# Placement of the GpSimd compressed-probability stacking copies in the last group of the NSA layer

A Trainium2 kernel in raw Bass, reviewed for correctness before it was run.

## The reference

~~~python
import jax
import jax.numpy as jnp
from jax import lax
import numpy as np
D_MODEL = 2048
BATCH = 1
SEQ = 256
DEPTH = 2
N_HEADS = 32
HEAD_DIM = 64
SWA_KV_HEADS = 4
SWA_WINDOW = 128
Q_BLOCK = 128
NSA_KV_HEADS = 4
CMP_LEN = 32
CMP_STRIDE = 16
CMP_HIDDEN = 512
SEL_LEN = 64
SEL_TOPK = 16
NSA_WINDOW = 512
D_FF = 5632
CONV_WIDTH = 3
RMS_EPS = 1e-6
MASK_VALUE = -1e30
FORCE_VALUE = 1e30
N_MIXERS = 2
N_SWA_LAYERS = (DEPTH + 1) // 2
N_NSA_LAYERS = DEPTH // 2
SWA_IN = N_HEADS * HEAD_DIM + 2 * SWA_KV_HEADS * HEAD_DIM
NSA_IN = N_HEADS * HEAD_DIM + 6 * NSA_KV_HEADS * HEAD_DIM + 3 * N_HEADS
F32 = jnp.float32
kernel_name = 'hybrid_swa_sink_nsa_convffn'
def rmsnorm(x, g):
    xf = x.astype(F32)
    y = xf * lax.rsqrt(jnp.mean(xf * xf, axis=-1, keepdims=True) + RMS_EPS)
    return (y * g.astype(F32)).astype(x.dtype)
def alibi_slopes(n):
    return jnp.exp2(-8.0 * jnp.arange(1, n + 1, dtype=F32) / n)
def masked_softmax(s, valid):
    s = jnp.where(valid, s, MASK_VALUE)
    m = jnp.max(s, axis=-1, keepdims=True)
    e = jnp.where(valid, jnp.exp(s - m), 0.0)
    return e / jnp.maximum(jnp.sum(e, axis=-1, keepdims=True), 1e-30)
def swa_sink_attention(h, w_in, b_in, sinks, w_o, b_o):
    B, S, _ = h.shape
    G = N_HEADS // SWA_KV_HEADS
    nb = S // Q_BLOCK
    proj = h @ w_in + b_in
    q, k, v = jnp.split(proj, [N_HEADS * HEAD_DIM, (N_HEADS + SWA_KV_HEADS) * HEAD_DIM], axis=-1)
    q = q.reshape(B, nb, Q_BLOCK, SWA_KV_HEADS, G, HEAD_DIM).astype(F32) * HEAD_DIM ** -0.5
    k = k.reshape(B, nb, Q_BLOCK, SWA_KV_HEADS, HEAD_DIM).astype(F32)
    v = v.reshape(B, nb, Q_BLOCK, SWA_KV_HEADS, HEAD_DIM).astype(F32)
    def with_prev(t):
        prev = jnp.pad(t[:, :-1], ((0, 0), (1, 0), (0, 0), (0, 0), (0, 0)))
        return jnp.concatenate([prev, t], axis=2)
    kk, vv = with_prev(k), with_prev(v)
    s = jnp.einsum('bnqkgd,bnskd->bnkgqs', q, kk)
    dist = Q_BLOCK + jnp.arange(Q_BLOCK)[:, None] - jnp.arange(2 * Q_BLOCK)[None, :]
    band = (dist >= 0) & (dist < SWA_WINDOW)
    key_pos = jnp.arange(nb)[:, None] * Q_BLOCK - Q_BLOCK + jnp.arange(2 * Q_BLOCK)[None, :]
    valid = band[None] & (key_pos >= 0)[:, None, :]
    slopes = alibi_slopes(N_HEADS).reshape(SWA_KV_HEADS, G)
    s = s - slopes[:, :, None, None] * dist.astype(F32)
    s = jnp.where(valid[:, None, None], s, MASK_VALUE)
    sink = sinks.astype(F32).reshape(SWA_KV_HEADS, G)[:, :, None]
    m = jnp.maximum(jnp.max(s, axis=-1), sink)
    e = jnp.exp(s - m[..., None])
    p = e / (jnp.sum(e, axis=-1, keepdims=True) + jnp.exp(sink - m)[..., None])
    o = jnp.einsum('bnkgqs,bnskd->bnqkgd', p, vv).reshape(B, S, N_HEADS * HEAD_DIM).astype(h.dtype)
    return o @ w_o + b_o
def compress_blocks(kv, pe, w1, b1, w2, b2):
    B, S, G, Dh = kv.shape
    n_cmp = (S - CMP_LEN) // CMP_STRIDE + 1
    idx = jnp.arange(n_cmp)[:, None] * CMP_STRIDE + jnp.arange(CMP_LEN)[None, :]
    blk = kv[:, idx] + pe[None, None, :, None, :]
    blk = blk.transpose(0, 1, 3, 2, 4).reshape(B, n_cmp, G, CMP_LEN * Dh)
    return jax.nn.gelu(blk @ w1 + b1) @ w2 + b2
def cmp_sel_overlap(S):
    n_cmp = (S - CMP_LEN) // CMP_STRIDE + 1
    cs = np.arange(n_cmp) * CMP_STRIDE
    ss = np.arange(S // SEL_LEN) * SEL_LEN
    ov = (cs[:, None] < ss[None, :] + SEL_LEN) & (cs[:, None] + CMP_LEN > ss[None, :])
    return jnp.asarray(ov.astype(np.float32))
def nsa_attention(h, w_in, cmp_pe, cmp_w1, cmp_b1, cmp_w2, cmp_b2, w_o):
    B, S, _ = h.shape
    G = NSA_KV_HEADS
    R = N_HEADS // G
    HD = N_HEADS * HEAD_DIM
    KD = G * HEAD_DIM
    proj = h @ w_in
    splits = [HD + i * KD for i in range(7)]
    q, kc, vc, ks, vs, kw, vw, gate = jnp.split(proj, splits, axis=-1)
    q = q.reshape(B, S, G, R, HEAD_DIM).astype(F32) * HEAD_DIM ** -0.5
    def to_kv(t):
        return t.reshape(B, S, G, HEAD_DIM)
    k_cmp = compress_blocks(to_kv(kc), cmp_pe[0], cmp_w1[0], cmp_b1[0], cmp_w2[0], cmp_b2[0]).astype(F32)
    v_cmp = compress_blocks(to_kv(vc), cmp_pe[1], cmp_w1[1], cmp_b1[1], cmp_w2[1], cmp_b2[1]).astype(F32)
    n_cmp = k_cmp.shape[1]
    cmp_end = jnp.arange(n_cmp) * CMP_STRIDE + CMP_LEN - 1
    overlap = cmp_sel_overlap(S)
    n_sel = S // SEL_LEN
    topk = min(SEL_TOPK, n_sel)
    k_sel = to_kv(ks).astype(F32).reshape(B, n_sel, SEL_LEN, G, HEAD_DIM).transpose(0, 3, 1, 2, 4)
    v_sel = to_kv(vs).astype(F32).reshape(B, n_sel, SEL_LEN, G, HEAD_DIM).transpose(0, 3, 1, 2, 4)
    pad = ((0, 0), (NSA_WINDOW, 0), (0, 0), (0, 0))
    k_win = jnp.pad(to_kv(kw).astype(F32), pad)
    v_win = jnp.pad(to_kv(vw).astype(F32), pad)
    gates = jax.nn.sigmoid(gate.astype(F32)).reshape(B, S, G, R, 3)
    slopes = alibi_slopes(N_HEADS).reshape(G, R)
    bi = jnp.arange(B)[:, None, None, None]
    gi = jnp.arange(G)[None, :, None, None]
    sel_ids = jnp.arange(n_sel)
    sel_off = jnp.arange(SEL_LEN)
    win_off = jnp.arange(Q_BLOCK + NSA_WINDOW)
    q_idx = jnp.arange(Q_BLOCK)
    def query_block(c):
        t0 = c * Q_BLOCK
        t = t0 + q_idx
        qc = lax.dynamic_slice_in_dim(q, t0, Q_BLOCK, axis=1)
        gc = lax.dynamic_slice_in_dim(gates, t0, Q_BLOCK, axis=1)
        d_cmp = t[:, None] - cmp_end[None, :]
        s = jnp.einsum('bqgrd,bngd->bgrqn', qc, k_cmp) - slopes[:, :, None, None] * d_cmp.astype(F32)
        p_cmp = masked_softmax(s, d_cmp >= 0)
        o_cmp = jnp.einsum('bgrqn,bngd->bqgrd', p_cmp, v_cmp)
        imp = jnp.einsum('bgrqn,nj->bgqj', p_cmp, overlap)
        cur = t // SEL_LEN
        causal = sel_ids[None, :] <= cur[:, None]
        forced = (sel_ids[None, :] == 0) | (sel_ids[None, :] == cur[:, None]) | (sel_ids[None, :] == cur[:, None] - 1)
        score = jnp.where(forced, FORCE_VALUE, jnp.where(causal, imp, MASK_VALUE))
        _, top = lax.top_k(score, topk)
        kg = k_sel[bi, gi, top].reshape(B, G, Q_BLOCK, topk * SEL_LEN, HEAD_DIM)
        vg = v_sel[bi, gi, top].reshape(B, G, Q_BLOCK, topk * SEL_LEN, HEAD_DIM)
        pos = (top[..., None] * SEL_LEN + sel_off).reshape(B, G, Q_BLOCK, topk * SEL_LEN)
        blk_ok = jnp.repeat(top <= cur[None, None, :, None], SEL_LEN, axis=-1)
        d_sel = t[None, None, :, None] - pos
        valid_sel = (d_sel >= 0) & blk_ok
        s = jnp.einsum('bqgrd,bgqsd->bgrqs', qc, kg) - slopes[None, :, :, None, None] * d_sel[:, :, None].astype(F32)
        p = masked_softmax(s, valid_sel[:, :, None])
        o_sel = jnp.einsum('bgrqs,bgqsd->bqgrd', p, vg)
        kwc = lax.dynamic_slice_in_dim(k_win, t0, Q_BLOCK + NSA_WINDOW, axis=1)
        vwc = lax.dynamic_slice_in_dim(v_win, t0, Q_BLOCK + NSA_WINDOW, axis=1)
        d_win = q_idx[:, None] + NSA_WINDOW - win_off[None, :]
        key_pos = t0 - NSA_WINDOW + win_off
        valid_win = (d_win >= 0) & (d_win < NSA_WINDOW) & (key_pos >= 0)[None, :]
        s = jnp.einsum('bqgrd,bsgd->bgrqs', qc, kwc) - slopes[:, :, None, None] * d_win.astype(F32)
        p = masked_softmax(s, valid_win)
        o_win = jnp.einsum('bgrqs,bsgd->bqgrd', p, vwc)
        o = gc[..., 0:1] * o_cmp + gc[..., 1:2] * o_sel + gc[..., 2:3] * o_win
        return o.reshape(B, Q_BLOCK, HD)
    out = lax.map(query_block, jnp.arange(S // Q_BLOCK))
    out = out.transpose(1, 0, 2, 3).reshape(B, S, HD).astype(h.dtype)
    return out @ w_o
def causal_dwconv(a, w, b):
    S = a.shape[1]
    ap = jnp.pad(a, ((0, 0), (CONV_WIDTH - 1, 0), (0, 0)))
    y = b + ap[:, 0:S] * w[0]
    for kk in range(1, CONV_WIDTH):
        y = y + ap[:, kk:kk + S] * w[kk]
    return y
def conv_ffn(h, w_gate, w_up, conv_w, conv_b, w_down):
    a = causal_dwconv(h @ w_gate, conv_w, conv_b)
    return (jax.nn.silu(a) * (h @ w_up)) @ w_down
def setup_inputs(seed: int = 0) -> dict:
    key = jax.random.key(seed)
    ks = iter(jax.random.split(key, 32))
    def rnd(shape, scale):
        return jax.random.normal(next(ks), shape, jnp.float32) * scale
    HD = N_HEADS * HEAD_DIM
    return {
        'x': rnd((BATCH, SEQ, D_MODEL), 1.0),
        'norm_g': 1.0 + rnd((DEPTH, 4, D_MODEL), 0.02),
        'swa_w_in': rnd((N_SWA_LAYERS, D_MODEL, SWA_IN), D_MODEL ** -0.5),
        'swa_b_in': rnd((N_SWA_LAYERS, SWA_IN), 0.02),
        'swa_sinks': rnd((N_SWA_LAYERS, N_HEADS), 0.5),
        'swa_w_o': rnd((N_SWA_LAYERS, HD, D_MODEL), HD ** -0.5),
        'swa_b_o': rnd((N_SWA_LAYERS, D_MODEL), 0.02),
        'nsa_w_in': rnd((N_NSA_LAYERS, D_MODEL, NSA_IN), D_MODEL ** -0.5),
        'nsa_cmp_pe': rnd((N_NSA_LAYERS, 2, CMP_LEN, HEAD_DIM), 0.1),
        'nsa_cmp_w1': rnd((N_NSA_LAYERS, 2, CMP_LEN * HEAD_DIM, CMP_HIDDEN), (CMP_LEN * HEAD_DIM) ** -0.5),
        'nsa_cmp_b1': rnd((N_NSA_LAYERS, 2, CMP_HIDDEN), 0.02),
        'nsa_cmp_w2': rnd((N_NSA_LAYERS, 2, CMP_HIDDEN, HEAD_DIM), CMP_HIDDEN ** -0.5),
        'nsa_cmp_b2': rnd((N_NSA_LAYERS, 2, HEAD_DIM), 0.02),
        'nsa_w_o': rnd((N_NSA_LAYERS, HD, D_MODEL), HD ** -0.5),
        'ffn_w_gate': rnd((DEPTH, D_MODEL, D_FF), D_MODEL ** -0.5),
        'ffn_w_up': rnd((DEPTH, D_MODEL, D_FF), D_MODEL ** -0.5),
        'ffn_conv_w': rnd((DEPTH, CONV_WIDTH, D_FF), CONV_WIDTH ** -0.5),
        'ffn_conv_b': rnd((DEPTH, D_FF), 0.02),
        'ffn_w_down': rnd((DEPTH, D_FF, D_MODEL), D_FF ** -0.5),
    }
def reference(x, norm_g, swa_w_in, swa_b_in, swa_sinks, swa_w_o, swa_b_o,
              nsa_w_in, nsa_cmp_pe, nsa_cmp_w1, nsa_cmp_b1, nsa_cmp_w2, nsa_cmp_b2, nsa_w_o,
              ffn_w_gate, ffn_w_up, ffn_conv_w, ffn_conv_b, ffn_w_down):
    for i in range(DEPTH):
        g = norm_g[i]
        h = rmsnorm(x, g[0])
        j = i // N_MIXERS
        if i % N_MIXERS == 0:
            mix = swa_sink_attention(h, swa_w_in[j], swa_b_in[j], swa_sinks[j], swa_w_o[j], swa_b_o[j])
        else:
            mix = nsa_attention(h, nsa_w_in[j], nsa_cmp_pe[j], nsa_cmp_w1[j], nsa_cmp_b1[j],
                                nsa_cmp_w2[j], nsa_cmp_b2[j], nsa_w_o[j])
        x = x + rmsnorm(mix, g[1])
        h = rmsnorm(x, g[2])
        x = x + rmsnorm(conv_ffn(h, ffn_w_gate[i], ffn_w_up[i], ffn_conv_w[i], ffn_conv_b[i], ffn_w_down[i]), g[3])
    return x
_drawn_inputs = setup_inputs
def setup_inputs(seed=0):
    import zlib
    import numpy as np
    out = dict(_drawn_inputs(seed))
    spreads = {}
    factors = {'nsa_cmp_b1': 6.862, 'nsa_cmp_b2': 4.131, 'ffn_conv_b': 3.557}
    for name, (base, spread) in spreads.items():
        noise = np.random.default_rng([zlib.crc32(name.encode()), seed]).standard_normal(out[name].shape)
        drawn = base * np.exp(spread * noise) if base else spread * noise
        out[name] = jnp.asarray(drawn.astype(out[name].dtype))
    for name, factor in factors.items():
        out[name] = (out[name] * factor).astype(out[name].dtype)
    return out
~~~

## The kernel before

This version passed the check below.

Parts that the change does not touch are left out, as marked.

~~~python
from contextlib import ExitStack
import numpy as np
import concourse.bass as bass
from concourse import mybir
F32 = mybir.dt.float32
F32R = mybir.dt.float32r
ALU = mybir.AluOpType
ACT = mybir.ActivationFunctionType
P = 128
S = 256
D = 2048
F = 5632
HD = 64
NH = 32
GROUPS = 4
HPG = NH // GROUPS
KT = D // P
FT = F // P
UNIT = 512
UT = UNIT // P
NF = F // UNIT
CK = 2
CW = CK * UNIT
RING = 4
CH = KT // CK
CHF = FT // CK
FC = CK * P
WINDOW = 128
CMP_LEN, CMP_STRIDE = 32, 16
NC = (S - CMP_LEN) // CMP_STRIDE + 1
EPS = 1e-6
FAR = 1e30
NO_KEY = 1e20
CAUSAL = S // 2 * 3
TT = S // P
NP = 16
KV0, Q0, O0, FF0, DN0 = 0, 1, 5, 9, 31
KC1, KS1, KW1, WK1, WV1, Q1, O1, FF1, DN1 = 35, 36, 37, 38, 39, 40, 44, 48, 70
UNITS = 74
MIXED = [(KS1, c) for c in range(4)] + [(u, c + d) for c in range(4) for u, d in ((KS1, 4), (WK1, 0))]
MIXED += [(u, c + d) for c in range(4) for u, d in ((KW1, 0), (WK1, 4))]
MIXED += [v for c in range(4) for v in ((KW1, c + 4), (WV1, 2 * c), (WV1, 2 * c + 1))]
MIXED += [(Q1, c) for c in range(8)]
TURNED_SUMS = 2
X_BANKS = 3
BLOCKS = 16
LAG = 2
FIRST_SLOT = 3
COMPRESSED, COMPRESSED_TURNED = -1, -2
LAST_SLOT = 47
PAIR_ORDER = [(0, c) for c in range(5)] + [(1, 0), (0, 5)] + [(1, c) for c in range(1, 6)] + [(0, 6), (0, 7), (1, 6), (1, 7)]
IDLE_PRODUCTS = (4, 3)
PAIR_ROWS = 2 * NP
STACK_ROWS = 3 * PAIR_ROWS
STACK_AFTER = {3: (0,), 5: (1,), 7: (2, 3)}
BLOCK_SPLITS = (8, 10, 12, 14)
FIRST_PRODUCTS = 10
OUT_PARTS = [(0, 4, 2), (4, 8, 4), (8, 12, 6), (12, 14, 7), (14, 15, 8), (15, 16, 9)]
def first_chunk(u):
    longer = min(max(u - DN0, 0), 4) + min(max(u - DN1, 0), 4)
    return CH * u + (CHF - CH) * longer
CHUNKS = first_chunk(UNITS)
MIXED_AT = first_chunk(KS1)
def used_up(u, c=CH - 1):
    return MIXED_AT + MIXED.index((u, c)) + 1
def freed_by(u, c=CH - 1):
    return MIXED.index((u, c)) + RING
def end_of(u):
    return first_chunk(u) + 14 if u in (O0, O1) else first_chunk(u + 1)
def halves_before(u):
    without = [b for base in (O0, DN0, O1, DN1) for b in range(base, base + 4)]
    without += [b for base in (Q0, Q1) for b in range(base, base + GROUPS)]
    without += [KS1, KW1, WK1, WV1]
    return UT * sum(v not in without for v in range(u))
def attention_items(layer):
    if layer == 0:
        return [(i, "swa") for i in range(HPG)]
    return [(0, "cmp")] + [(2 * p + h, k) for p in range(HPG // 2) for k in ("sel", "win") for h in range(2)]
def attention_pairs(layer):
    if layer == 0:
        return [(2 * n, 2 * n + 1) for n in range(HPG // 2)]
    return [(0,)] + [(2 * n + 1, 2 * n + 2) for n in range(HPG)]
def pair_steps():
    per, slots = len(attention_pairs(0)), CH * UT
    last = (GROUPS - 1) * per
    final = 2 * (per + LAG + 1) - 1
    at = [[[] for _ in range(slots)] for _ in range(GROUPS - 1)] + [[[] for _ in range(LAST_SLOT + 1)]]
    for k in range(2 * (GROUPS * per + LAG + 1)):
        m, h = divmod(k, 2)
        if m < last:
            slot = FIRST_SLOT + k * slots // (2 * per)
        else:
            slot = (GROUPS - 1) * slots + FIRST_SLOT + (k - 2 * last) * (LAST_SLOT - FIRST_SLOT) // final
        host = min(slot // slots, GROUPS - 1)
        at[host][slot - host * slots].append((m, h))
    return at
def block_steps():
    unit = CH * UT
    at = [unit * g + o for g in range(GROUPS - 1) for o in (8, 16, 24, 32)]
    at += [unit * (GROUPS - 1) + o for o in (8, 14, 20, 26, 32, 40)]
    scored = [(0, 2, 4, 6)] * 12 + [(0, 1, 3, 4)] * 4 + [(0, 2, 4, 6)] * 2
    turned = [(1, 3, 5, 7)] * 12 + [(1, 2, 4, 5)] * 4 + [(1, 3, 5, 7)] * 2
    scoring, raising, turning = [[[[] for _ in range(unit)] for _ in range(GROUPS - 1)] + [[[] for _ in range(LAST_SLOT + 1)]]
                                 for _ in range(3)]
    def put(where, slot, what):
        host = min(slot // unit, GROUPS - 1)
        where[host][slot - host * unit].append(what)
    for b in range(BLOCKS + 2):
        if b % 4 == 0 and b < BLOCKS:
            put(scoring, at[b] - 5, (b, COMPRESSED))
            put(scoring, at[b] - 2, (b, COMPRESSED_TURNED))
        if b % 4 == 1 and b < BLOCKS:
            put(turning, at[b], (b - 1, COMPRESSED))
        for k in range(4):
            put(scoring, at[b] + scored[b][k], (b, k))
            if b < BLOCKS:
                put(raising, at[b] + turned[b][k], (b, k))
            if 1 <= b <= BLOCKS:
                put(turning, at[b] + turned[b][k], (b - 1, k))
    return scoring, raising, turning
def block_pairs(b):
    first = (2 * HPG // 2 + 1) * (b // 4) + 1 + 2 * (b % 4)
    return (first, first + 1)
def compressed_pair(b):
    return (2 * HPG // 2 + 1) * (b // 4)
def block_of(layer, m):
    if layer == 0:
        return divmod(m, 2)
    g, r = divmod(m, 2 * HPG // 2 + 1)
    return 4 * g + (r - 1) // 2, (r - 1) % 2
def build_program(nc, x, gains, stream, b_in, b_o, sinks, conv, pe, b1, w2, b2k, b2v, w_gates, out):
    with ExitStack() as ctx:
        def sb(name, shape, dt=F32, c=ctx):
            return c.enter_context(nc.sbuf_tensor(name, [P] + shape if isinstance(shape, list) else shape, dt))
        def sem(name):
            return ctx.enter_context(nc.semaphore(name))
        sets = [ctx.enter_context(nc.psum_tensor(f"set{i}", [P, UT, 512], F32)) for i in range(2)]
        ps_scores = [[sets[1][:, 0, :], sets[1][:, 1, :]], [sets[0][:, 2, :], sets[0][:, 3, :]]]
        ps_turned = sets[1][:, 2, :]
        ps_o = sets[1][:, 3, :]
        norm_banks = [sets[0], sets[1], sets[0], sets[1], sets[1]]
        raw = sb("raw", [RING, CW])
        whi = sb("whi", [RING, CW], F32R)
        wlo = sb("wlo", [RING, CW], F32R)
        x_sb = sb("x_sb", [CH, TT, FC])
        with ExitStack() as c:
            half = sb("half", [2, UT, S], F32, c)
        with ExitStack() as c:
            turned = sb("turned", [2, 2, CAUSAL], F32, c)
            vc_g = sb("vc_g", [GROUPS, 2, HD], F32R, c)
        sb("hold_half", [2 * UT * S])
        ones = sb("ones", [P])
        ident = sb("ident", [P])
        fold = sb("fold", [HD])
        diag = sb("diag", [TT, P])
        rnorm = sb("rnorm", [S])
        g_sb = sb("g_sb", [8, KT])
        post_sb = sb("post_sb", [5, KT])
        post_rows = sb("post_rows", [P])
        conv_sb = sb("conv_sb", [2, NF, 4 * UT])
        b_in_sb = sb("b_in_sb", [20])
        b_q = sb("b_q", [16])
        sq_x = sb("sq_x", [TT, 4])
        sq_y = sb("sq_y", [TT, 4])
        sq_total = sb("sq_total", [TT])
        y_part = sb("y_part", [TT])
        root = sb("root", [TT])
        r_token = sb("r_token", [TT])
        sinks_sb = sb("sinks_sb", [NH])
        neg_sinks = sb("neg_sinks", [NH])
        b1_sb = sb("b1_sb", [2, UT])
        b2k_sb = sb("b2k_sb", [1])
        b2v_sb = sb("b2v_sb", [HD])
        pe_sb = sb("pe_sb", [2, CMP_LEN])
        eps = sb("eps", [1])
        spare = sb("spare", [1])
        with ExitStack() as c:
            hs = sb("hs", [KT, 2 * S], F32R, c)
        with ExitStack() as c:
            bo_rows = sb("bo_rows", [D], F32, c)
            gain_rows = sb("gain_rows", [D], F32, c)
            y = sb("y", [CH, TT, FC], F32, c)
        sb("hold_h", [KT * 2 * S], F32R)
        with ExitStack() as c:
            hid = sb("hid", [FT, 2 * S], F32R, c)
            gate_in = sb("gate_in", [UT, S + 2], F32, c)
            gate = sb("gate", [UT, S], F32, c)
            cw = sb("cw", [UT, 4], F32, c)
        with ExitStack() as c:
            sb("under_squares", [FT, 2 * S], F32, c)
            unread = sb("unread", [TT, UNIT], F32, c)
        with ExitStack() as c:
            out_f = sb("out_f", [KT, S], F32, c)
        with ExitStack() as c:
            with ExitStack() as c2:
                xT = sb("xT", [KT, S], F32, c2)
# ... lines 197 to 253 left out
        rows = nc.dram_tensor("rows", [5, D], F32, kind="Internal").ap()
# ... lines 255 to 300 left out
        N_CONST = 9
# ... lines 302 to 309 left out
        def h_before(n):
            return CH * n
        def group_pair(layer, m):
            return divmod(m, len(attention_pairs(layer)))
        def pair_heads(layer, m):
            return attention_pairs(layer)[group_pair(layer, m)[1]]
        def pair_item(layer, m):
            return attention_items(layer)[pair_heads(layer, m)[0]]
        def item(layer, m, h):
            g, n = group_pair(layer, m)
            return items_before(layer, g) + attention_pairs(layer)[n][h]
        def items_through(layer, m):
            return item(layer, m, -1) + 1
        def scaled_item(layer, m, h):
            g, n = group_pair(layer, m)
            return item(layer, m, h) if layer == 0 else item(layer, m, h) - (g + 1)
        def bias_made(layer, g, i, kind):
# ... lines 327 to 336 left out
        PAIRS = [GROUPS * len(attention_pairs(layer)) for layer in range(2)]
# ... lines 338 to 396 left out
            fetch_run(first_chunk(O1 + 2), CHUNKS)
            for lo, hi, copies in OUT_PARTS:
                sp.wait_ge(out_ready, copies)
                sp.dma_start(out[:, lo:hi], out_f[:, lo:hi]).then_inc(out_done, 16)
            sp.wait_ge(out_done, 16 * len(OUT_PARTS))
        @block.gpsimd
        def _(pool):
            nc.gpsimd.memset(ones[:], 1.0).then_inc(filled, 1)
            nc.gpsimd.memset(eps[:], EPS).then_inc(filled, 1)
            nc.gpsimd.memset(ident[:], 0.0).then_inc(filled, 1)
            pool.wait_ge(filled, 3)
            nc.gpsimd.affine_select(out=ident[:], in_=ident[:], compare_op=ALU.not_equal, fill=1.0, base=0,
                                    pattern=[[-1, P]], channel_multiplier=1).then_inc(filled, 1)
            pool.wait_ge(filled, 4)
            nc.gpsimd.tensor_tensor(fold[:], ident[:, 0:HD], ident[:, HD:P], ALU.add).then_inc(filled, 1)
            pool_sem = [0]
            made = sem("made")
            def step(ins):
                pool_sem[0] += 1
                ins.then_inc(made, 1)
                pool.wait_ge(made, pool_sem[0])
            def causal(t, window):
                step(nc.gpsimd.affine_select(out=t[:, 0:P], in_=t[:, 0:P], compare_op=ALU.is_ge, fill=FAR,
                                             base=0, pattern=[[-1, P]], channel_multiplier=1))
                last = nc.gpsimd.affine_select(out=t[:, P:], in_=t[:, P:], compare_op=ALU.is_ge, fill=FAR,
                                               base=P, pattern=[[-1, S]], channel_multiplier=1)
                if window:
                    step(last)
                    last = nc.gpsimd.affine_select(out=t[:, P:], in_=t[:, P:], compare_op=ALU.is_ge, fill=FAR,
                                                   base=WINDOW - 1 - P, pattern=[[1, S]], channel_multiplier=-1)
                return last
            def bias_tables(layer):
                step(nc.gpsimd.iota(dist[:, 0:P], pattern=[[-1, P]], base=0, channel_multiplier=1,
                                    allow_small_or_imprecise_dtypes=True))
                step(nc.gpsimd.iota(dist[:, P:], pattern=[[-1, S]], base=P, channel_multiplier=1,
                                    allow_small_or_imprecise_dtypes=True))
                for i in range(HPG):
                    slope = float(np.exp2(np.float32(-8.0 * (i + 1) / NH)))
                    step(nc.gpsimd.tensor_scalar(bias[:, i, :], dist[:], slope, 1.0, ALU.mult, ALU.mult))
                    causal(bias[:, i, :], layer == 0).then_inc(bias_ready, 1)
                if layer == 1:
                    step(nc.gpsimd.iota(dist[:, 0:2 * NP].rearrange("p (t n) -> p t n", t=TT),
                                        pattern=[[P, TT], [-CMP_STRIDE, NP]], base=1 - CMP_LEN, channel_multiplier=1,
                                        allow_small_or_imprecise_dtypes=True))
                    for i in range(HPG):
                        slope = float(np.exp2(np.float32(-8.0 * (i + 1) / NH)))
                        step(nc.gpsimd.tensor_scalar(bias_c[:, :, i, :], dist[:, 0:2 * NP].rearrange("p (t n) -> p t n", t=TT),
                                                     slope, 1.0, ALU.mult, ALU.mult))
                    nc.gpsimd.affine_select(out=bias_c[:], in_=bias_c[:], compare_op=ALU.is_ge, fill=FAR, base=1 - CMP_LEN,
                                            pattern=[[P, TT], [0, HPG], [-CMP_STRIDE, NP]],
                                            channel_multiplier=1).then_inc(bias_ready, 1)
                    step(nc.gpsimd.memset(kc_all[:], 0.0))
                    step(nc.gpsimd.memset(repeat[:], 0.0))
                    for g in range(GROUPS):
                        step(nc.gpsimd.tensor_copy(repeat[0:GROUPS * NC, g, :, 0:NC],
                                                   ident[0:GROUPS * NC, g * NC:(g + 1) * NC].unsqueeze(1).to_broadcast(
                                                       [GROUPS * NC, HPG, NC])))
                    step(nc.gpsimd.memset(own_head[:], 1.0))
                    step(nc.gpsimd.affine_select(out=own_head[:], in_=own_head[:], compare_op=ALU.is_ge, fill=0.0, base=0,
                                                 pattern=[[-NP, HPG]], channel_multiplier=1))
                    step(nc.gpsimd.affine_select(out=own_head[:], in_=own_head[:], compare_op=ALU.is_ge, fill=0.0,
                                                 base=NP - 1, pattern=[[NP, HPG]], channel_multiplier=-1))
                    step(nc.gpsimd.tensor_tensor(own_pair[:], own_head[:, 0:2], own_head[:, 2:4], ALU.add))
                    nc.gpsimd.tensor_tensor(own_pair[:], own_pair[:], own_head[:, 4:6], ALU.add).then_inc(cmp_made, 1)
                    pool.wait_ge(cmp_made, 1)
            def mask_values():
                for part, at in ((0, slice(0, 2 * PAIR_ROWS)), (1, slice(2 * PAIR_ROWS, STACK_ROWS))):
                    for g in range(GROUPS):
                        rows_of = 2 * PAIR_ROWS if part == 0 else PAIR_ROWS
                        ins = nc.gpsimd.tensor_tensor(
                            vc_g[at, g],
                            vc_rep[at, part, g * HD:(g + 1) * HD].bitcast(F32).unsqueeze(1).to_broadcast([rows_of, 2, HD]),
                            own_pair[at].unsqueeze(2).to_broadcast([rows_of, 2, HD]), ALU.mult)
                        ins.then_inc(v_staged, 1)
                        pool.wait_ge(v_staged, GROUPS * part + g + 1)
            def stack_pair(g, p):
                pool.wait_ge(turned_low, g + 1)
                if g > 0:
                    pool.wait_ge(o_ready, items_through(1, block_pairs(4 * (g - 1) + p)[1]))
                own = slice(p * PAIR_ROWS, (p + 1) * PAIR_ROWS)
                for k, part in enumerate((0, 1, 0)):
                    nc.gpsimd.tensor_copy(stack_c[k * PAIR_ROWS:(k + 1) * PAIR_ROWS, p, :],
                                          turned_c[own, part, :]).then_inc(stacked, 1)
                    pool.wait_ge(stacked, 3 * (UT * g + p) + k + 1)
            for layer in range(2):
                if layer == 1:
                    pool.wait_ge(chunk_used, first_chunk(KC1))
                    nc.gpsimd.memset(blocks[0][:, :, :, GROUPS * NC:HD].bitcast(F32), 0.0).then_inc(pads_ready, 1)
                    nc.gpsimd.memset(blocks[1][:, :, :, GROUPS * NC:HD].bitcast(F32), 0.0).then_inc(pads_ready, 1)
                else:
                    pool.wait_ge(chunk_used, 2)
                bias_tables(layer)
                if layer == 1:
                    pool.wait_ge(gates_ready, 1)
                    pool.wait_ge(vc_rep_ready, 1)
                    mask_values()
                def normalize(m):
                    i, kind = pair_item(layer, m)
                    g = group_pair(layer, m)[0]
                    if kind == "cmp":
                        return
                    b, n = block_of(layer, m)
                    pool.wait_ge(recip_ready, items_through(layer, m))
                    pool.sem_inc(passed_pool, 1)
                    ends = (0, P, CAUSAL)
                    for h, s in enumerate(pair_heads(layer, m)):
                        i, kind = attention_items(layer)[s]
                        if kind == "swa":
                            e = probs[:, b % 2, n, h, :]
                            nc.gpsimd.tensor_tensor(e[:, P:S], e[:, P:S], e[:, S:CAUSAL], ALU.add).then_inc(rows_merged, 1)
                            nc.gpsimd.tensor_scalar(e[:, 0:P], e[:, 0:P], recip[:, n, h, 0:1], 1.0, ALU.mult, ALU.mult)
                            pool.wait_ge(rows_merged, 2 * m + h + 1)
                            nc.gpsimd.tensor_scalar(e[:, P:S], e[:, P:S], recip[:, n, h, 1:2], 1.0, ALU.mult,
                                                    ALU.mult).then_inc(probs_ready, 1)
                            continue
                        for t in range(TT):
                            e = probs[:, b % 2, n, h, ends[t]:ends[t + 1]]
                            r = recip[:, n, h, t:t + 1]
                            c = 3 * HPG * g + 3 * i + {"sel": 1, "win": 2}[kind]
                            ins = nc.gpsimd.tensor_scalar(e, e, r, gates[:, t, c:c + 1], ALU.mult, ALU.mult)
                        ins.then_inc(probs_ready, 1)
                def mask_turned(m):
                    n = m % 2
                    pool.wait_ge(turned_copied, items_through(layer, m))
                    nc.gpsimd.affine_select(out=turned[:, n, :, S:CAUSAL], in_=turned[:, n, :, P:S], compare_op=ALU.is_ge,
                                            fill=0.0, base=0, pattern=[[0, 2], [1, P]],
                                            channel_multiplier=-1).then_inc(turned_masked, 1)
                def next_bias(m):
                    g = group_pair(layer, m)[0]
                    if g == GROUPS - 1:
                        return
                    for h, s in enumerate(pair_heads(layer, m)):
                        i, kind = attention_items(layer)[s]
                        if kind == "sel":
                            continue
                        pool.wait_ge(scores_read, item(layer, m, h) + 1)
                        pool.sem_inc(passed_pool, 1)
                        t = bias_c[:].rearrange("p a b n -> p (a b n)") if kind == "cmp" else bias[:, i, :]
                        nc.gpsimd.tensor_scalar(t, t, 0.25, 1.0, ALU.mult, ALU.mult).then_inc(bias_ready, 1)
                for m in range(PAIRS[layer]):
                    normalize(m)
                    next_bias(m)
                    if layer == 0 and m > 0:
                        mask_turned(m - 1)
                    if layer == 1:
                        g, r = group_pair(layer, m)
                        if r in STACK_AFTER:
                            pool.wait_ge(probs_ready, scaled_item(layer, m, -1) + 1)
                        for p in STACK_AFTER.get(r, ()):
                            stack_pair(g, p)
                if layer == 0:
                    mask_turned(PAIRS[0] - 1)
                ff = FF0 if layer == 0 else FF1
                pool.wait_ge(chunk_used, first_chunk(ff))
                nc.gpsimd.tensor_copy(cw[:].rearrange("p a b -> p (a b)"), conv_sb[:, layer, 0, :]).then_inc(cw_ready, 1)
                with pool.Fori(1, NF) as f:
                    pool.wait_ge(conv_step, f * 3 + layer * 3 * NF)
                    nc.gpsimd.tensor_copy(cw[:].rearrange("p a b -> p (a b)"),
                                          conv_sb[:, layer, f, :]).then_inc(cw_ready, 1)
        @block.tensor
        def _(pe):
            mm = nc.tensor.matmul
            def chunk(c, last_c, g, slot, u, rhs, width, kt0, at, tile_before=None, spread=0, low_ready=0):
                w = width
                for j in range(CK):
                    first, final = c == 0 and j == 0, c == last_c and j == CK - 1
                    r = rhs(kt0 + j)
                    def high(t):
                        cols = slice(j * UNIT + t * P, j * UNIT + (t + 1) * P)
                        return mm(sets[set_of(u)][:, t, 0:2 * w], whi[:, slot, cols], r, start=first, stop=final)
                    def low(t):
                        cols = slice(j * UNIT + t * P, j * UNIT + (t + 1) * P)
                        return mm(sets[set_of(u)][:, t, w:2 * w], wlo[:, slot, cols], r[:, 0:w], start=False, stop=False)
                    if first and low_ready:
                        pe.wait_ge(lo_ready, g + 1)
                        for t in range(UT):
                            if t >= CK and set_of(u) == 0:
                                pe.wait_ge(evacuated, UT * (u - 1) + CK * (t - 1))
                            elif at is not None:
                                pe.wait_ge(evacuated, at + t)
                            mm(sets[set_of(u)][:, t, 0:w], whi[:, slot, t * P:(t + 1) * P], r[:, 0:w], start=True, stop=False)
                            low(t)
                        pe.wait_ge(h_half, low_ready)
                        for t in range(UT):
                            mm(sets[set_of(u)][:, t, w:2 * w], whi[:, slot, t * P:(t + 1) * P], r[:, w:2 * w], start=False,
                               stop=False)
                        continue
                    if u == KV0 and j == 0 and c < last_c:
                        if c == 0:
                            pe.wait_ge(h_first, 1)
                        pe.wait_ge(*((hi_first, 1) if c == 0 else (hi_ready, g + 1)))
                        for t in range(UT):
                            high(t)
                        pe.wait_ge(*((lo_first, 1) if c == 0 else (lo_ready, g + 1)))
                        for t in range(UT):
                            low(t)
                        if c == 0:
                            pe.wait_ge(h_ready, 1)
                            pe.wait_ge(lo_ready, 1)
                        continue
                    for t in range(UT + 1):
                        if t < UT:
                            if tile_before and t % CK == 0:
                                tile_before(c * UT + j * CK + t // CK)
                            if c == 0 and j == 0 and at is not None:
                                pe.wait_ge(evacuated, at + t)
                            if c == 0 and j == 0 and t == UT - 1 and spread:
                                pe.wait_ge(rnorm_ready, spread + 1)
                            if j == 0 and t == 0:
                                pe.wait_ge(lo_ready, g + 1)
                        if final:
                            if t < UT:
                                low(t)
                            if t > 0:
                                last = high(t - 1)
                        else:
                            if t < UT:
                                high(t)
                            if t > 0:
                                last = low(t - 1)
                last.then_inc(chunk_used, 1)
            def unit(u, source, lp=None, width=S, waits=None, tile_before=None, after_chunk=None, spread=0, low_ready=0):
                n = CH
                v = before_in_set(u)
                more_g, more_e = (lp[0] * lp[1], lp[0] * lp[2]) if lp else (0, 0)
                at = None if v is None else more_e + (UT * v + 1)
                for c in range(n):
                    g0 = first_chunk(u) + c
                    if waits:
                        waits(c)
                    chunk(c, n - 1, more_g + g0, g0 % RING, u, lambda kt: source[:, kt, :], width, CK * c, at,
                          tile_before, spread, low_ready)
                    if after_chunk:
                        after_chunk(c)
            def token_chunk(u, k, source, c, g, tile_before=None):
                n = CHF if source is hid else CH
                if c == n - 1:
                    turns = [(j, t, i) for t in range(TT) for j in range(CK) for i in range(3)]
                else:
                    turns = [(j, t, i) for j in range(CK) for i in range(3) for t in range(TT)]
                for m, (j, t, i) in enumerate(turns):
                    kt = CK * c + j
                    cols = slice(j * UNIT, (j + 1) * UNIT)
                    if tile_before and m % 3 == 0:
                        tile_before(m // 3)
                    if kt == 0 and i == 0:
                        pe.wait_ge(evacuated, UT * (u if u == O1 else u - 1))
                    if m == 0:
                        pe.wait_ge(lo_ready, g + 1)
                    part = slice(S * (i == 2) + t * P, S * (i == 2) + (t + 1) * P)
                    w = wlo if i == 1 else whi
                    final = kt == CK * n - 1 and i == 2
                    ins = mm(sets[0][:, CK * (k % 2) + t, :], source[:, kt, part], w[:, g % RING, cols],
                             start=kt == 0 and i == 0, stop=final)
                    if final and t == 0:
                        ins.then_inc(y_first, 1)
                ins.then_inc(chunk_used, 1)
            def token_unit(u, k, source, waits=None):
                for c in range(CHF if source is hid else CH):
                    if waits:
                        waits(c)
                    token_chunk(u, k, source, c, first_chunk(u) + c)
            def output_pair(u, waits, before):
                for n, (k, c) in enumerate(PAIR_ORDER):
                    if (u, k, c) == (O1, 1, 0):
                        pe.wait_ge(scores_read, items_before(1, GROUPS - 1))
                    waits(c)
                    token_chunk(u + k, k, os_, c, first_chunk(u) + n,
                                (lambda tile, n=n: before(n * UT + tile)) if n * UT <= LAST_SLOT else None)
            def turn_x(n, c):
                if n == 0:
                    pe.wait_ge(x_in[c], 16)
                    if c >= X_BANKS:
                        pe.wait_ge(x_copied, c - X_BANKS + 1)
                elif n < 4 and c == 0:
                    keep_busy(0)
                    pe.wait_ge(x_half, TT * (n - 1) + 1)
                else:
                    pe.wait_ge(x_ready, CH * (n - 1) + c + 1 - (TURNED_SUMS if n == 4 else 0))
                if n == 4 and c >= UT:
                    pe.wait_ge(out_ready, c - UT + 1)
                for kt in range(CK):
                    for t in range(TT):
                        if c == 0 and 1 <= n < 4:
                            if kt == 0 and t == 1:
                                ins.then_inc(x_half_turned, 1)
                                keep_busy(1)
                                pe.wait_ge(x_half, TT * n)
                            if kt == 1 and t == 0:
# ... lines 686 to 765 left out
            def attention(layer, host):
# ... lines 767 to 772 left out
                def scores(m, n):
                    i, kind = pair_item(layer, m)
                    g = group_pair(layer, m)[0]
                    if kind == "cmp" and m >= 1:
                        pe.wait_ge(scores_read, item(layer, m - 1, 0))
# ... lines 778 to 802 left out
                def turn(m, h):
# ... lines 804 to 806 left out
                    if pair_item(layer, m)[1] == "cmp":
                        pe.wait_ge(cmp_probs, group_pair(layer, m)[0] + 1)
                        for t in range(TT):
                            ins = nc.tensor.transpose(ps_turned[:, t * P:(t + 1) * P],
# ... lines 811 to 818 left out
                def outputs(m, n):
                    i, kind = pair_item(layer, m)
                    g = group_pair(layer, m)[0]
                    p = i // 2
                    pe.wait_ge(turned_copied, items_through(layer, m))
# ... lines 824 to 855 left out
                def blocks_before(tile):
                    for b, k in scoring[tile]:
# ... lines 858 to 861 left out
                        if b < BLOCKS and k in (0, 2):
                            pairs = block_pairs(b)
                            last_group = group_pair(layer, pairs[0])[0] == GROUPS - 1
                            if last_group or k == 0:
                                scores(pairs[k // 2], k // 2)
                            if k == 0 and not last_group:
                                scores(pairs[1], 1)
                        if k == 0 and b >= 2:
# ... lines 870 to 1030 left out
        def _(act):
            A = nc.scalar.activation
# ... lines 1033 to 1172 left out
            def attention(layer, host):
# ... lines 1174 to 1177 left out
                def copy_turned(m, h):
                    act.wait_ge(probs_turned, item(layer, m, h) + 1)
                    if pair_item(layer, m)[1] == "cmp":
                        if m > 0:
                            act.wait_ge(stacked, 3 * UT * group_pair(layer, m)[0])
                        A(scored_c[:], ps_turned[:, 0:S], ACT.Copy)
                        A(turned_c[:, 0, :], ps_turned[:, 0:S], ACT.Copy).then_inc(turned_copied, 1)
# ... lines 1185 to 1192 left out
                def copy_scores(m):
                    g = group_pair(layer, m)[0]
                    act.wait_ge(cmp_scored, g + 1)
                    if g > 0:
                        act.wait_ge(turned_low, g)
                    A(scored_c[:], ps_scores[0][1][:, 0:S], ACT.Copy).then_inc(cmp_copied, 1)
                def exponents(m, h):
                    g, n = group_pair(layer, m)
                    i, kind = attention_items(layer)[attention_pairs(layer)[n][h]]
                    if kind == "cmp":
# ... lines 1203 to 1216 left out
                def pair_high(m):
                    g = group_pair(layer, m)[0]
                    p = pair_item(layer, m)[0] // 2
                    act.wait_ge(o_ready, items_through(layer, m))
# ... lines 1221 to 1412 left out
        def _(dve):
            V = nc.vector
# ... lines 1415 to 1632 left out
            def attention(layer, host):
# ... lines 1634 to 1637 left out
                def add_bias(m, h):
                    g, n = group_pair(layer, m)
                    i, kind = attention_items(layer)[attention_pairs(layer)[n][h]]
                    b = 0 if kind == "cmp" else block_of(layer, m)[1]
# ... lines 1642 to 1666 left out
                def reciprocals(m):
                    g = group_pair(layer, m)[0]
                    i, kind = pair_item(layer, m)
                    dve.wait_ge(exp_ready, items_through(layer, m))
# ... lines 1671 to 1699 left out
                def pair_low(m):
                    g = group_pair(layer, m)[0]
                    p = pair_item(layer, m)[0] // 2
                    dve.wait_ge(o_hi_ready, 16 * layer + 4 * g + (p + 1))
# ... lines 1704 to 1918 left out
def kernel(**a):
# ... lines 1920 to 1958 left out
    for name, v in arrays.items():
        arrays[name] = v = np.ascontiguousarray(v)
        args[name] = nc.dram_tensor(f"in_{name}", v.shape, mybir.dt.from_np(v.dtype), kind="ExternalInput").ap()
    out = nc.dram_tensor("out_y", [P, KT, S], F32, kind="ExternalOutput").ap()
# ... lines 1963 to 1967 left out
~~~

## The change

In the last group of layer 1, the copies that fill `stack_c` for pairs 0, 1 and 2 are issued before the GpSimd engine normalises pairs 3, 5 and 7. Previously they came after those normalisations and a wait on their completion. Pair 3 is still stacked after pair 7. The output products that read `stack_c` can then start sooner at the tail of the attention, where little other work hides the copies; the other groups keep their order.

~~~diff
--- before.py
+++ after.py
@@ -52,8 +52,10 @@
 IDLE_PRODUCTS = (4, 3)
 PAIR_ROWS = 2 * NP
 STACK_ROWS = 3 * PAIR_ROWS
 STACK_AFTER = {3: (0,), 5: (1,), 7: (2, 3)}
+LAST_STACK_BEFORE = {3: (0,), 5: (1,), 7: (2,)}
+LAST_STACK_AFTER = {7: (3,)}
 BLOCK_SPLITS = (8, 10, 12, 14)
 FIRST_PRODUCTS = 10
 OUT_PARTS = [(0, 4, 2), (4, 8, 4), (8, 12, 6), (12, 14, 7), (14, 15, 8), (15, 16, 9)]
 def first_chunk(u):
@@ -533,17 +535,21 @@
                         pool.sem_inc(passed_pool, 1)
                         t = bias_c[:].rearrange("p a b n -> p (a b n)") if kind == "cmp" else bias[:, i, :]
                         nc.gpsimd.tensor_scalar(t, t, 0.25, 1.0, ALU.mult, ALU.mult).then_inc(bias_ready, 1)
                 for m in range(PAIRS[layer]):
+                    g, r = group_pair(layer, m)
+                    last_group = layer == 1 and g == GROUPS - 1
+                    for p in LAST_STACK_BEFORE.get(r, ()) if last_group else ():
+                        stack_pair(g, p)
                     normalize(m)
                     next_bias(m)
                     if layer == 0 and m > 0:
                         mask_turned(m - 1)
                     if layer == 1:
-                        g, r = group_pair(layer, m)
-                        if r in STACK_AFTER:
+                        after = LAST_STACK_AFTER if last_group else STACK_AFTER
+                        if r in after:
                             pool.wait_ge(probs_ready, scaled_item(layer, m, -1) + 1)
-                        for p in STACK_AFTER.get(r, ()):
+                        for p in after.get(r, ()):
                             stack_pair(g, p)
                 if layer == 0:
                     mask_turned(PAIRS[0] - 1)
                 ff = FF0 if layer == 0 else FF1
~~~

## The check

The check is the build for the chip, then a run in the instruction-level simulator with its race detector on. The run must end, and the outputs must be finite and agree with the reference within bounds. The ways it can end:

A. it passes
B. a data race: two accesses to the same memory (SBUF, PSUM or DRAM) that nothing orders, a PSUM bank conflict among them
C. a semaphore race: a wait that different increments can meet, or an increment or clear that is not ordered with a wait and can change what the wait sees
D. deadlock or hang: instructions wait on each other for ever, whether the build finds the cycle, the simulator stops, or the run times out
E. NaN or inf turns up in an output or on the way
F. wrong values: finite, but they differ from the reference by more than the check allows
G. a read of memory that was never written or still holds another tile's data, or an access out of bounds
H. the build refuses the kernel: no space, an operand or instruction that the hardware rules do not allow, or a check of the builder such as low-precision accumulation
I. the chip stops the program with an error

## The review, before the run

**Trips and counts.** Layer 1 has nine pairs per group, so the last group is m = 27..35. The stacks now sit before m = 30 (p=0), before m = 32 (p=1), before m = 34 (p=2) and after m = 34 (p=3). Each p runs once, still in order 0, 1, 2, 3. Groups 0 to 2 leave `stacked` at 36. The self-waits `3 * (UT * g + p) + k + 1` are then 37–39, 40–42, 43–45 and 46–48, so no threshold moves. `LAST_STACK_BEFORE.get(r, ()) if last_group else ()` parses as one conditional. `last_group` is false throughout layer 0, so assigning `g, r` there is harmless.

**Deadlock, the main risk.** GpSimd now blocks on `turned_low >= 4` before `normalize(30)`, so nothing leading to `turned_low` may need `probs_ready` or `passed_pool` of pair 30.
- The compressed chain goes through `cmp_probs`, the PE transpose, the ScalarE copy into `turned_c` and the step that signals `turned_low`. `normalize` returns at once for "cmp", so GpSimd is not in that chain.
- `block_steps` puts `(12, COMPRESSED)` in `turning` at slot 14 of the last host. Block 13, which owns pair 30, is raised only at slots 15, 16, 18 and 19. The wait should therefore be met before `recip_ready` for pair 30.
- Turning block 12 needs pairs 28 and 29, and both are normalised before stack 0.
- ScalarE's `act.wait_ge(stacked, 3 * UT * ...)` for this group needs 36, which group 2 has already supplied.

**`o_ready` waits.** Stacks 0..3 wait for pairs 20, 22, 24 and 26 (blocks 8..11). PE emits outputs two blocks late, so block 10 finishes in block 12's step (slot 8) and block 11 in block 13's step (slot 14). Stack 2 now precedes `normalize(34)`, which belongs to block 15, so its wait is old by then. Stack 3 has not moved. No cycle found.

**Consumers.** Outputs of blocks 12..15 come in steps 14..17 and need stacks 0..3. Each stack is issued no later than before. `normalize(35)` still follows stack 3, whose `o_ready` condition is already met.

**Data hazards.**
- Overwriting `stack_c[:, p]` while group 2's products read it is still guarded by `o_ready`.
- `turned_c` is read after `turned_low`, and there is no later group to overwrite it.
- PE reads after `stacked`, and each copy increments it on completion.

**The dropped `probs_ready` wait.** At r = 3 and 5, GpSimd no longer waits for its own normalisation before copying.
- The copies read `turned_c` and write `stack_c`; `normalize` touches `probs`, `recip` and `gates`. No byte is shared by name, so the Trainium skill's GpSimd rule about partitions written by another core in the preceding instruction does not apply.
- Another engine could have been using `stacked` as indirect proof that pair 30 was scaled, for example before rewriting `recip[:, n]`. Pairs 28, 29 and 31 and all of layer 0 follow the same reuse pattern without a matching stack wait in time. The ordering must therefore come from something other than `stacked`.
- `mask_turned` and `next_bias` already follow `normalize` without such a wait.

**Semaphores.** `stacked` and `probs_ready` are each still incremented by GpSimd in the same order. `passed_pool` gets the same increments in the same sequence; for pair 30 it only moves behind stack 0. If VectorE throttles on it, it can require pair 30 only after issuing that pair's reciprocals, which come after the instruction that signals `turned_low`.

**Shapes and numerics.** The copies, partition ranges (32-row blocks), dtypes and values are unchanged.

**Least trusted place.** `pool.wait_ge(turned_low, g + 1)` ahead of `normalize(30)` deserves the least trust, because the step that raises `turned_low` is in omitted lines. The slot tables support the order.

Chances: A 85%, B 4%, C 3%, D 6%, E 0.5%, F 0.5%, G 0.5%, H 0.3%, I 0.2%.

Forecast: A

## The result

The version failed with a data race.

~~~text
RaceCondition: Serialization hazard (Pool instruction with Q7 core 2 reading SBUF partitions 32-47 then Pool instruction with Q7 core 0 reading SBUF partitions 32-47): the earlier instruction is Pool instruction #426 and engine Pool is only synchronized with Pool instructions through #418 when the current instruction issues; two Q7 cores both reading, or both writing, the same 16 SBUF partitions at the same time can corrupt data and hang the Pool engine (seen on trn2 hardware). Make the Pool engine wait for the earlier instruction's completion before it issues the current one.
Earlier instruction:
I-1313 :  PL TensorScalarPtr out=[dt.float32@probs_set+2816:[[3072, 128], [1, 256]]] in=[dt.float32@probs_set+2816:[[3072, 128], [1, 256]], dt.float32@recip_set+7:[[8, 128], [1, 1]], dt.float32@gates_set+179:[[192, 128], [1, 1]]] op0=AluOpType.mult reverse0=False op1=AluOpType.mult reverse1=False apply_transpose=False is_tensor_scalar_addr=False is_scalar_tensor_tensor=False is_tensor_tensor_scan=False negate_second_output=False  update:S[probs_ready]++1
Current instruction:
I-1316 :  PL TensorCopy wait:S[o_ready]>=75 out=[dt.float32r@stack_c_set+256:[[1024, 32], [1, 256]]] in=[dt.float32r@turned_c_set+16384:[[512, 32], [1, 256]]]  update:S[stacked]++1
~~~

## The repair

A later version passed the same check. Against the failing version:

~~~diff
--- before.py
+++ after.py
@@ -532,20 +532,22 @@
                         if kind == "sel":
                             continue
                         pool.wait_ge(scores_read, item(layer, m, h) + 1)
                         pool.sem_inc(passed_pool, 1)
                         t = bias_c[:].rearrange("p a b n -> p (a b n)") if kind == "cmp" else bias[:, i, :]
                         nc.gpsimd.tensor_scalar(t, t, 0.25, 1.0, ALU.mult, ALU.mult).then_inc(bias_ready, 1)
                 for m in range(PAIRS[layer]):
                     g, r = group_pair(layer, m)
                     last_group = layer == 1 and g == GROUPS - 1
-                    for p in LAST_STACK_BEFORE.get(r, ()) if last_group else ():
-                        stack_pair(g, p)
+                    if last_group and r in LAST_STACK_BEFORE:
+                        pool.wait_ge(probs_ready, scaled_item(layer, m - 1, -1) + 1)
+                        for p in LAST_STACK_BEFORE[r]:
+                            stack_pair(g, p)
                     normalize(m)
                     next_bias(m)
                     if layer == 0 and m > 0:
                         mask_turned(m - 1)
                     if layer == 1:
                         after = LAST_STACK_AFTER if last_group else STACK_AFTER
                         if r in after:
                             pool.wait_ge(probs_ready, scaled_item(layer, m, -1) + 1)
                         for p in after.get(r, ()):
~~~

## Why

The fault is the removal of a GpSimd self-wait. Before the change, `pool.wait_ge(probs_ready, scaled_item(layer, m, -1) + 1)` stood in front of every `stack_pair` call at r = 3, 5 and 7. After it, the last group calls `stack_pair(g, p)` for p = 0, 1, 2 ahead of `normalize(m)` with no such wait. Only `turned_low`, `o_ready` and the copies' own `stacked` waits remain, and none of them says that the previous `normalize` has finished.

**Locating the trip.** In the earlier instruction, `gates_set+179` in a row of 192 is t = 1, c = 83. That is 3·8·3 + 3·3 + 2, so g = 3, i = 3, "win". This is the second item of pair r = 4, m = 31, and the instruction is the last of `normalize(31)`. In the current instruction, `stack_c_set+256` in a row of 1024 is p = 1 at partition 0, and `turned_c_set+16384` in a row of 512 is partition 32. This is the first copy (k = 0) of `stack_pair(3, 1)`, issued just before `normalize(32)`. The wait `S[o_ready]>=75` fits p = 1: pair 22 ends at 66 + 9 items.

**Why it is a hazard.** The `normalize` instruction spans 128 partitions, so Q7 core 2 reads partitions 32-47. The copy writes partitions 0-31 from partitions 32-63. The tool gives the read of 32-47, the first 16 rows of the input, to core 0. Two cores can then read the same 16 partitions at once. The buffers differ (`probs` and `turned_c`), but the tool's rule concerns partitions, not bytes.

**The number 418.** Each `normalize` of a two-item pair in layer 1 issues four `tensor_scalar` instructions. `normalize(30)` and `normalize(31)` make eight, which fits 419 to 426. Number 418 is then the last copy of `stack_pair(3, 0)`, the last instruction that GpSimd waited for.

**Why p = 0 did not trip.** Its first copy goes from partitions 0-31 to partitions 0-31, so each core stays on its own rows, and the copy is waited for before the next one. This is worked out from the code and agrees with the tool first objecting at p = 1. By the same arithmetic p = 2, placed after `normalize(33)`, would have cores 0 and 1 read partitions 64-95; not run.

**The repair.** The line that removes the fault is `pool.wait_ge(probs_ready, scaled_item(layer, m - 1, -1) + 1)`. For m = 32 the threshold is 83 + 8 − 4 + 1 = 88. Layer 0 gives 32 increments, groups 0 to 2 of layer 1 give 48, and pairs 28 to 31 give 8, also 88. The wait is therefore met only when the last instruction of `normalize(31)` has completed. For r = 3 and r = 7 the thresholds are 84 and 92, which match in the same way. The preceding pair is never "cmp", since m − 1 has r = 2, 4 or 6.

This is a cure: it restores the missing order, and the copies still run ahead of the next `normalize`. Rewriting the conditional loop as `if last_group and r in LAST_STACK_BEFORE:` only gives the wait a place to stand.

**Not settled.** The evidence does not show whether the wait at r = 3 is needed on a chip. By the partition argument it is not.

## On a chip

Harm on the chip is possible: the tool message says that two Q7 cores reading the same 16 partitions at once "can corrupt data and hang the Pool engine (seen on trn2 hardware)". The Trainium skill's GPSIMD Engine Reference supports the window, since a core starts the next Pool instruction as soon as its own share of the last one is done. That reference states only the read-after-write case, so the read-against-read harm rests on the tool message alone.

## The review in hindsight

The review found the cause and then cleared it. It noted that "GpSimd no longer waits for its own normalisation before copying", but dismissed this with "No byte is shared by name, so the Trainium skill's GpSimd rule … does not apply." It assumed that only shared bytes can collide, and never asked which core reads which partitions.

The code shows the crossing: `stack_c[k * PAIR_ROWS:(k + 1) * PAIR_ROWS, p, :]` is written from `turned_c[own, part, :]`. For p = 1, k = 0 that is rows 0-31 from rows 32-63, so cores 0 and 1 leave their own partitions.

The precedent "`mask_turned` and `next_bias` already follow `normalize` without such a wait" does not carry over, because those instructions read and write the same partitions.

The review also listed the lost wait only for r = 3 and 5, although stack 2 before r = 7 lost it too.

The skill page states the write-then-read case and not the read-against-read case. Even so, the wait that these copies lost was GpSimd waiting on a semaphore that GpSimd itself raises, which suggested that it ordered GpSimd against itself.

## What to carry to other kernels

When GpSimd instructions are moved, treat each wait on a semaphore that GpSimd itself raises as ordering between its Q7 cores, and carry it along or show why it is not needed. For every GpSimd instruction, write down which core reads and which core writes which 16 partitions, and compare that with every GpSimd instruction, earlier or later, that no wait orders against it. Different buffers do not make the pair safe: the checker objects to two cores reading the same 16 partitions with no wait between them.
